# A change to a kernel

A Trainium2 kernel in Tile for eight cores. Each change is traced through the code before it is run; then its result is given, and at the end why.

## The inputs

From the reference program:

~~~python
D_MODEL = 2048
BATCH = 1
SEQ = 256
DEPTH = 1
DEC_BATCH = 1
DEC_SEQ = 256
PAST_LEN = 128
D_MIX = D_MODEL
W_RG = D_MIX // 2
RG_BLOCKS = 4
RG_BS = W_RG // RG_BLOCKS
RG_C = 8.0
CONV_W = 4
CONV_LEFT = 2
GLA_HEADS = 4
GLA_DV = (D_MIX - W_RG) // GLA_HEADS
GLA_DK = GLA_DV // 2
GK_RANK = 16
GATE_NORM = 16.0
CHUNK = 64
D_FF = 4 * D_MODEL
EPS = 1e-6
QK_W = GLA_HEADS * GLA_DK
V_W = GLA_HEADS * GLA_DV
P_IN = 2 * W_RG + 2 * QK_W + 2 * V_W + 2 * GK_RANK
kernel_name = 'hymba_style_rglru_gla_encoder'
_drawn_inputs = setup_float32
def setup_float32(seed: int = 0) -> dict:
    key = jax.random.key(0)
    ks = jax.random.split(key, 32)
    f32 = jnp.float32
    def nrm(k, shape, scale):
        return scale * jax.random.normal(k, shape, f32)
    def gain(k, n):
        return 1.0 + 0.05 * jax.random.normal(k, (DEPTH, n), f32)
    def lam(k):
        u = jax.random.uniform(k, (DEPTH, W_RG), f32, 0.9, 0.999)
        sg = u ** (1.0 / RG_C)
        return jnp.log(sg) - jnp.log1p(-sg)
    return {
        'x_prompt': jax.random.normal(ks[0], (BATCH, SEQ, D_MODEL), f32),
        'x_sample': jax.random.normal(ks[1], (DEC_BATCH, DEC_SEQ, D_MODEL), f32),
        'norm_mix_pre': gain(ks[2], D_MODEL),
        'w_in': nrm(ks[3], (DEPTH, D_MODEL, P_IN), D_MODEL ** -0.5),
        'rg_conv_w': nrm(ks[4], (DEPTH, CONV_W, W_RG), CONV_W ** -0.5),
        'rg_conv_b': nrm(ks[5], (DEPTH, W_RG), 0.02),
        'rg_a_w_fwd': nrm(ks[6], (DEPTH, RG_BLOCKS, RG_BS, RG_BS), RG_BS ** -0.5),
        'rg_a_b_fwd': nrm(ks[7], (DEPTH, W_RG), 0.02),
        'rg_i_w_fwd': nrm(ks[8], (DEPTH, RG_BLOCKS, RG_BS, RG_BS), RG_BS ** -0.5),
        'rg_i_b_fwd': nrm(ks[9], (DEPTH, W_RG), 0.02),
        'rg_lambda_fwd': lam(ks[10]),
        'rg_a_w_bwd': nrm(ks[11], (DEPTH, RG_BLOCKS, RG_BS, RG_BS), RG_BS ** -0.5),
        'rg_a_b_bwd': nrm(ks[12], (DEPTH, W_RG), 0.02),
        'rg_i_w_bwd': nrm(ks[13], (DEPTH, RG_BLOCKS, RG_BS, RG_BS), RG_BS ** -0.5),
        'rg_i_b_bwd': nrm(ks[14], (DEPTH, W_RG), 0.02),
        'rg_lambda_bwd': lam(ks[15]),
        'gla_gk_w_fwd': nrm(ks[16], (DEPTH, GK_RANK, QK_W), GK_RANK ** -0.5),
        'gla_gk_b_fwd': nrm(ks[17], (DEPTH, QK_W), 0.1),
        'gla_gk_w_bwd': nrm(ks[18], (DEPTH, GK_RANK, QK_W), GK_RANK ** -0.5),
        'gla_gk_b_bwd': nrm(ks[19], (DEPTH, QK_W), 0.1),
        'gla_norm': gain(ks[20], GLA_DV),
        'w_out': nrm(ks[21], (DEPTH, D_MIX, D_MODEL), D_MIX ** -0.5),
        'norm_mix_post': gain(ks[22], D_MODEL),
        'norm_ffn_pre': gain(ks[23], D_MODEL),
        'w_up': nrm(ks[24], (DEPTH, D_MODEL, D_FF), D_MODEL ** -0.5),
        'w_down': nrm(ks[25], (DEPTH, D_FF, D_MODEL), D_FF ** -0.5),
        'norm_ffn_post': gain(ks[26], D_MODEL),
    }
def setup_float32(seed=0):
    import zlib
    import numpy as np
    out = dict(_drawn_inputs(seed))
    spreads = {}
    factors = {'rg_a_b_fwd': 40.523,
     'rg_i_b_fwd': 23.885,
     'rg_a_b_bwd': 42.371,
     'rg_i_b_bwd': 21.993,
     'gla_gk_b_fwd': 3.536,
     'gla_gk_b_bwd': 3.623}
    for name, (base, spread) in spreads.items():
        noise = np.random.default_rng([zlib.crc32(name.encode()), seed]).standard_normal(out[name].shape)
        drawn = base * np.exp(spread * noise) if base else spread * noise
        out[name] = __import__('jax').numpy.asarray(drawn.astype(out[name].dtype))
    for name, factor in factors.items():
        out[name] = (out[name] * factor).astype(out[name].dtype)
    return out
def setup_inputs():
    return {k: jnp.asarray(v).astype(jnp.bfloat16) for k, v in setup_float32(0).items()}
~~~

## The kernel

This version passes the check below. Parts that the changes do not touch are left out, as marked.

~~~python
import ml_dtypes
import numpy as np
import concourse.bass as bass
from concourse import mybir
F32 = mybir.dt.float32
BF = mybir.dt.bfloat16
ACT = mybir.ActivationFunctionType
OP = mybir.AluOpType
G8 = [list(range(8))]
D = 2048
EPS = 1e-6
NB = ("core_a", "core_b")
ALL = ("core_a", "core_b", "hbm")
def input_shard_spec():
    s = {
        "rg_conv_w": (None, None, NB),
        "rg_conv_b": (None, NB),
        "gla_gk_w_fwd": (None, None, NB),
        "gla_gk_w_bwd": (None, None, NB),
        "gla_gk_b_fwd": (None, NB),
        "gla_gk_b_bwd": (None, NB),
        "w_up": (None, None, ALL),
# ... lines 23 to 32 left out
    ident = np.eye(128, dtype=np.float32)
# ... lines 34 to 51 left out
def kernel(tc, ins, outs):
    nc = tc.nc
    V, S, P, T, Q = nc.vector, nc.scalar, nc.gpsimd, nc.tensor, nc.sync
    pid = nc.partition_id()
# ... lines 56 to 58 left out
    xs = [ins["x_prompt"], ins["x_sample"]]
    cm_d = nc.inline_tensor(_consts(), name="c_cm")
    ET = mybir.EngineType
    with tc.sbuf_pool(name="sb", bufs=1) as pool, tc.sbuf_pool(name="wk", bufs=2) as wk, \
# ... lines 63 to 65 left out
        def sb(shape, dt, name, tag=None):
            return pool.tile(shape, dt, name=name, tag=tag or name)
        def mm_tile():
            return pm.tile([128, 512], F32, name="mm")
# ... lines 70 to 72 left out
        def prow_load(ap, n):
            nonlocal r0
            prm_ops.append((r0, n, ap))
            r0 += n
            return r0 - n
        def rows(nm):
            return ins[nm][0].rearrange("(m c) -> m c", c=128)
# ... lines 80 to 91 left out
        P.dma_start(out=idt[:], in_=cm_d[:, 0:128])
        cmb = sb([128, 844], BF, "cmb")
        ident, maskX, maskY = idt[:], cmb[:, 128:256], cmb[:, 256:320]
        Z, ZA = cmb[:, 320:456], cmb[:, 456:588]
        w_in = ins["w_in"][0].rearrange("(k p) c -> p k c", p=128)
        def win(off, n, name, eng=Q, split=1):
            t = sb([128, 16, n], BF, name)
            for i in range(split):
                ks = slice(i * 16 // split, (i + 1) * 16 // split)
                eng.dma_start(out=t[:, ks], in_=w_in[:, ks, off])
            return t
# ... lines 103 to 106 left out
        P.dma_start(out=prow[:], in_=ins["norm_mix_pre"][0].rearrange("(r c) -> r c", c=128))
        P.dma_start(out=gkw[0:16, 0, :], in_=ins["gla_gk_w_fwd"][0])
        P.dma_start(out=gkw[16:32, 1, :], in_=ins["gla_gk_w_bwd"][0])
        for i, (a, n, ap) in enumerate(prm_ops):
            (S if i < 3 else P).dma_start(out=prm_r[a // 12][a % 12:a % 12 + n, :], in_=ap)
        rgw = [sb([128, 2, 256], BF, "rgw%d" % i) for i in range(4)]
        def load_rgw(i):
            nm = "rg_%s_w_%s" % (("a", "i")[i % 2], ("fwd", "bwd")[i // 2])
            Q.dma_start(out=rgw[i][:], in_=ins[nm][0, 0].rearrange("(k p) c -> p k c", p=128))
        x_sb = sb([128, 2, D], BF, "x_sb")
        def load_x(s):
            for a in range(2):
                Q.dma_start(out=x_sb[:, a, :], in_=xs[s][0, a * 128:(a + 1) * 128, :], cond=(s_id == s))
        load_x(0)
        load_x(1)
        w_rx = win(bass.ds(n256, 256), 256, "w_rx", S, 2)
        prow2 = sb([18, 128], BF, "prow2")
        Q.dma_start(out=prow2[0:16, :], in_=rows("norm_ffn_pre"))
        Q.dma_start(out=prow2[16:18, :], in_=rows("gla_norm"))
        w_qk = sb([128, 2, 16, 128], BF, "w_q")
        Q.dma_start(out=w_qk[:, 0], in_=w_in[:, :, bass.ds(n128 + 2048, 128)])
        for i in range(4):
            load_rgw(i)
        w_gt = win(bass.ds(n256 + 1024, 256), 256, "w_gt", Q, 2)
        Q.dma_start(out=w_qk[:, 1], in_=w_in[:, :, bass.ds(n128 + 2560, 128)])
        w_q, w_k = w_qk[:, 0], w_qk[:, 1]
        w_g = win(bass.ds(n256 + 4096, 256), 256, "w_g")
        w_v = win(bass.ds(n256 + 3072, 256), 256, "w_v")
        Q.dma_start(out=cmb[:, 128:844], in_=cm_d[:, 128:844])
        wpost = sb([128, 512], BF, "wpost")
        def load_wpost(j):
            Q.dma_start(out=wpost[j::4], in_=ins["norm_mix_post"][0:1, j * 512:(j + 1) * 512].to_broadcast([32, 512]))
        wfin = sb([128, 256], BF, "wfin")
        def load_wfin(j):
            Q.dma_start(out=wfin[j::8], in_=ins["norm_ffn_post"][0:1, j * 256:(j + 1) * 256].to_broadcast([16, 256]))
        xres = sb([128, 2, 512], BF, "xres")
        for s in range(2):
            Q.dma_start(out=xres[s * 64:s * 64 + 64, :, :],
                        in_=xs[s][0, bass.ds(pid * 32, 32), :].rearrange("(h t) (j f) -> (t j) h f", h=2, j=4))
            load_wpost(2 * s)
            load_wpost(2 * s + 1)
        w_o = sb([128, 4, D], BF, "w_o")
        wod = ins["w_out"][0]
        for h in range(2):
            Q.dma_start(out=w_o[:, 2 * h:2 * h + 2, :],
                        in_=wod[bass.ds(n256 + 1024 * h, 256), :].rearrange("(k p) c -> p k c", p=128))
        w_u = sb([128, 16, 1024], BF, "w_u")
        wud = ins["w_up"][0].rearrange("(k p) c -> p k c", p=128)
        def load_wu(eng, c):
            eng.dma_start(out=w_u[:, :, c * 256:(c + 1) * 256], in_=wud[:, :, c * 256:(c + 1) * 256])
        for c in range(2):
            load_wu(Q, c)
            for j in range(4):
                load_wfin(4 * c + j)
        epsb = sb([128, 1], F32, "epsb")
        V.memset(epsb[:], EPS)
        oneb = sb([128, 1], F32, "oneb")
        V.memset(oneb[:], 16.0 + 2.0 ** -19)
        dum = sb([128, 1], F32, "dum")
        S.activation(dum[:], epsb[:], ACT.Abs_reciprocal_sqrt)
        onesf = sb([128, 128], F32, "onesf")
        V.memset(onesf[:], 1.0)
# ... lines 169 to 172 left out
        PC = sb([128, 2, 257], F32, "PC")
# ... lines 174 to 176 left out
        V.memset(xp[:, :, 258:259], 0.0)
        warm = wk.tile([128, D], BF, name="part")
        V.memset(warm[:, 0:512], 0.0)
        pw = mm_tile()
        def warm_up(n):
            for _ in range(n):
                T.matmul(pw[:], warm[:, 0:128], warm[:, 0:512], start=True, stop=True)
        warm_up(4)
        identf = sb([128, 128], F32, "identf")
        V.tensor_copy(identf[:], ident)
        wpT = sb([128, 16], F32, "wpT")
        t0 = ps.tile([128, 16], BF, name="small")
        T.transpose(t0[:], prow[:], ident[0:16, 0:16])
        V.tensor_copy(wpT[:], t0[:])
        warm_up(4)
        xT = sb([128, 16, 256], BF, "xT")
        ss = sb([128, 4], F32, "ss")
        tps = [pm.tile([128, 4, 2, 128], BF, name="mm") for _ in range(4)]
        pl = pt.tile([32, 256], F32, name="tp")
        def squares(a, i):
            junk = wk.tile([128, D], BF, name="part")
            S.activation(junk[:, 0:1024], x_sb[:, a, i * 1024:(i + 1) * 1024], ACT.Square,
                         accum_out=ss[:, 2 * i + a:2 * i + a + 1])
        for a in range(2):
            ts = slice(a * 128, (a + 1) * 128)
            for g in range(4):
                for k in range(4):
                    kk = g * 4 + k
                    T.transpose(tps[g][:, k, a, :], x_sb[:, a, kk * 128:(kk + 1) * 128], ident)
                if g == 3:
                    for k in range(4):
                        kk = g * 4 + k
                        S.activation(xT[:, kk, ts], tps[g][:, k, a, :], ACT.Copy, scale=wpT[:, kk:kk + 1])
                else:
                    V.tensor_tensor(xT[:, g * 4:g * 4 + 4, ts], tps[g][:, :, a, :],
                                    wpT[:, g * 4:g * 4 + 4].unsqueeze(2).to_broadcast([128, 4, 128]), OP.mult)
            if a == 0:
                squares(0, 0)
        for a in range(2):
            ts = slice(a * 128, (a + 1) * 128)
            for k in range(16):
                T.matmul(pl[:, ts], w_lr[:, k, :], xT[:, k, ts], start=(k == 0), stop=(k == 15))
        squares(0, 1)
        squares(1, 0)
        junk = wk.tile([128, D], BF, name="part")
        xh = x_sb[:, 1, 1024:2048]
        V.tensor_tensor_reduce(junk[:, 0:1024], xh, xh, 1.0, 0.0, OP.mult, OP.add, ss[:, 3:4])
        V.tensor_tensor(ss[:, 0:2], ss[:, 0:2], ss[:, 2:4], OP.add)
        rt = sb([128, 2], F32, "rt")
        S.activation(rt[:], ss[:, 0:2], ACT.Abs_reciprocal_sqrt, bias=epsb[:], scale=1.0 / D)
        S.activation(dum[:], epsb[:], ACT.Exp)
        def proj(w, m0, m, ps_out):
            for k in range(16):
                T.matmul(ps_out, w[:, k, m0:m0 + m], xT[:, k, :], start=(k == 0), stop=(k == 15))
        def half(m):
            return slice(m * 256, (m + 1) * 256)
        px = [mm_tile() for _ in range(2)]
        prm = sb([128, 24], F32, "prm")
        def prm_load(i):
            t1 = ps.tile([128, 12], BF, name="small")
            T.transpose(t1[:], prm_r[i][:], ident[0:12, 0:12])
            V.tensor_copy(prm[:, i * 12:i * 12 + 12], t1[:])
        prm_load(0)
        dg = sb([128, 2, 128], F32, "dg")
        rbp = ps.tile([128, 256], F32, name="small")
        for a in range(2):
            V.tensor_scalar(dg[:, a, :], identf[:], rt[:, a:a + 1], None, OP.mult)
        cdg = sb([128, 8, 128], BF, "cdg")
        for i in range(8):
            V.tensor_scalar(cdg[:, i, :], ident, prm[:, i_cw + i:i_cw + i + 1], None, OP.mult)
        for kb in range(2):
            for m in range(2):
                for k in range(kb * 8, kb * 8 + 8):
                    T.matmul(px[m][:, 0:256], w_rx[:, k, m * 128:(m + 1) * 128], xT[:, k, :], start=(k == 0), stop=(k == 15))
                if kb == 1 and m == 0:
                    for a in range(2):
                        T.matmul(rbp[:, a * 128:(a + 1) * 128], onesf[:], dg[:, a, :], start=True, stop=True)
                    rb = sb([128, 256], F32, "rb")
                    V.tensor_copy(rb[:], rbp[:])
# ... lines 256 to 281 left out
        qk = sb([128, 2, 256], F32, "qk")
# ... lines 283 to 290 left out
        Rr = sb([128, 2, 2, 128], F32, "Rr")
# ... lines 292 to 328 left out
        EF = [EF_t[:, i] for i in range(2)]
        FF = [sb([128, 2, 256], BF, "FF%d" % i) for i in range(2)]
        FX = [[sb([128, 128], BF, "FX%d%d" % (i, d)) for d in range(2)] for i in range(2)]
# ... lines 332 to 334 left out
        def factors(i, eng):
            eng.tensor_tensor(FF[i][:], qk[:, i, :].unsqueeze(1).to_broadcast([128, 2, 256]), EF[i], OP.mult)
            for d in range(2):
                blk = 1 - d if i == 0 else d
                eng.tensor_scalar(FX[i][d][:], FF[i][:, d, blk * 128:blk * 128 + 128], cx[:, d, blk:blk + 1], None, OP.mult)
# ... lines 340 to 360 left out
        bsum8 = sb([128, 128], F32, "bsum8")
        V.tensor_copy(bsum8[:], cmb[:, 716:844])
        prm2 = sb([128, 18], F32, "prm2")
        t2_ = ps.tile([128, 18], BF, name="small")
        T.transpose(t2_[:], prow2[:], ident[0:18, 0:18])
        V.tensor_copy(prm2[:], t2_[:])
        wfT = prm2[:, 0:16]
# ... lines 368 to 374 left out
        A = [sb([128, 256], BF, "A%d" % j) for j in range(2)]
        mm = lambda o, l, r: T.matmul(o, l, r, start=True, stop=True)
        def scores(blk):
            qF, kF, qB, kB = [FF[i][:, d, blk * 128:(blk + 1) * 128] for d, i in ((0, 0), (0, 1), (1, 0), (1, 1))]
            pa = pt.tile([128, 192], F32, name="tp")
# ... lines 380 to 384 left out
            t2 = wk.tile([128, 64], BF, name="t2")
# ... lines 386 to 392 left out
        def vproj(a, n=1):
            w = 256 // n
            for i in range(n):
                pv = mm_tile()
                for k in range(16):
                    T.matmul(pv[:, 0:w], xT[:, k, a * 128:(a + 1) * 128], w_v[:, k, i * w:(i + 1) * w],
                             start=(k == 0), stop=(k == 15))
                S.activation(vt[:, a, i * w:(i + 1) * w], pv[:, 0:w], ACT.Copy, scale=rt[:, a:a + 1])
        us = {}
        def rg_u(d, m):
            c = d * 2 + m
            us[d, m] = wk.tile([128, 256], F32, name="u_", bufs=4)
            P.tensor_tensor(us[d, m][:], ix_t[:, c], rs_t[:, c], OP.mult)
        def rg_scan(m):
            for d in range(2):
                u, a_ = us[d, m], a_t[:, d * 2 + m]
                if d == 0:
                    V.tensor_tensor_scan(u[:], a_, u[:], 0.0, OP.mult, OP.add)
                else:
                    V.tensor_tensor_scan(u[:, ::-1], a_[:, ::-1], u[:, ::-1], 0.0, OP.mult, OP.add)
            hm = wk.tile([128, 256], F32, name="hsum")
            V.tensor_tensor(hm[:], us[0, m][:], us[1, m][:], OP.add)
            return hm
        mixT = sb([128, 4, 2, 8, 16], BF, "mixT")
        def tok(ap):
            return ap.rearrange("p (s h t) -> p s h t", s=8, h=2)
        def mix(i):
            return mixT[:, i, :, :, :].rearrange("p h s t -> p s h t")
# ... lines 421 to 436 left out
        po_t = [mm_tile(), pt.tile([128, 256], F32, name="tp")]
        pcsA = [mm_tile() for _ in range(4)] + [pt.tile([128, 256], F32, name="tp")]
        def wout(pcs, h, ks, c):
            lo, hi = ((0, 512), (512, 1024), (1024, 1536), (1536, 1792), (1792, 2048))[c]
            for k in ks:
                T.matmul(pcs[c][:, 0:hi - lo], mixT[:, k, h, :, :].rearrange("p s t -> p (s t)"),
                         w_o[:, k, lo:hi], start=(k == 0), stop=(k == 3))
# ... lines 444 to 452 left out
        pss = ps.tile([128, 256], F32, name="small")
        for m in range(2):
            T.matmul(pss[:], onesb[:], osq[:, m, :], start=(m == 0), stop=(m == 1))
        ro = sb([128, 256], F32, "ro")
        S.activation(ro[:], pss[:], ACT.Abs_reciprocal_sqrt, scale=1.0 / 256, bias=epsb[:])
        for c in range(5):
            wout(pcsA, 0, (1,), c)
# ... lines 460 to 462 left out
        for m in range(2):
            V.tensor_tensor(mix(2 + m), tok(og[:, m, :]), tok(ro[:]), OP.mult)
        w_d = [sb([128, 8, 512], BF, "w_d%d" % c, tag=("w_gt", "w_g", "w_v", "xT")[c]) for c in range(4)]
        wdd = ins["w_down"][0].rearrange("(k p) c -> p k c", p=128)
        def load_wd(eng, c):
            eng.dma_start(out=w_d[c][:], in_=wdd[:, :, c * 512:(c + 1) * 512])
        x1 = sb([128, 4, 256], F32, "x1")
        e2 = sb([128, 4], F32, "e2")
        hall = [sb([128, 4096], BF, "hall%d" % h, tag=("hall0", "rg_all")[h]) for h in range(2)]
        rcvm_t = sb([128, 2, D], BF, "rcvm", tag="w_q")
        uT = sb([128, 8, 2, 256], BF, "uT", tag="x_sb")
        def evac(i, out, in_):
            if i % 2:
                S.copy(out, in_)
            else:
                V.tensor_copy(out, in_)
        def a2a(cc, rcv, part, sem):
            return cc.remote_dma_broadcast_einops(rcv, part, remote_sem=sem,
                                                  rearrange="R (S t) f -> S (R t) f", sizes={"t": 16})
        pieces = ((0, 1), (1, 1), (2, 2))
        def hpiece(h, i):
            q0, nq = pieces[i]
            return hall[h][:, q0 * 1024:(q0 + nq) * 1024].rearrange("p (r f) -> p r f", r=8)
        def keep_warm(n, rhs):
            pw = mm_tile()
            for _ in range(n):
                T.matmul(pw[:], ident, rhs, start=True, stop=True)
        with tc.collective(replica_groups=G8, shared_outs=[rcvm_t[:], hall[0][:], hall[1][:]], sems=11) as cc:
            sems = list(cc.sems)
            pmx = {}
            def mid_sel(h, js):
                if h not in pmx:
                    pmx[h] = [pt.tile([128, 256], F32, name="tp") for _ in range(2)]
                for j in js:
                    for i in range(2):
                        T.matmul(pmx[h][i][:], ZA[:, 3 - j:131 - j], rcvm_t[:, h, j * 512 + i * 256:j * 512 + i * 256 + 256],
                                 start=(j == 0), stop=(j == 3))
            def finish_mid(h):
                s1 = wk.tile([128, 2], F32, name="s1m")
                jk = wk.tile([128, 512], BF, name="jk")
                tm = wk.tile([128, 512], F32, name="tm")
                for i in range(2):
                    S.activation(jk[:, half(i)], pmx[h][i][:], ACT.Square, accum_out=s1[:, i:i + 1])
                    V.tensor_tensor(tm[:, half(i)], pmx[h][i][:], wpost[:, half(i)], OP.mult)
                yield
                pst = ps.tile([128, 1], F32, name="small")
                for i in range(2):
                    T.matmul(pst[:], bsum[:], s1[:, i:i + 1], start=(i == 0), stop=(i == 1))
                r1 = wk.tile([128, 1], F32, name="r1")
                S.activation(r1[:], pst[:], ACT.Abs_reciprocal_sqrt, scale=1.0 / D, bias=epsb[:])
                x1b = wk.tile([128, 512], BF, name="x1b")
                hT = sb([128, 4, 4, 32], BF, "hT%d" % h)
                incs = []
                def xpart(i):
                    q0, nq = pieces[i]
                    cs = slice(q0 * 128, (q0 + nq) * 128)
                    V.scalar_tensor_tensor(x1b[:, cs], tm[:, cs], r1[:], xres[:, h, cs], OP.mult, OP.add)
                xpart(0)
                xpart(1)
                yield
                for i, (q0, nq) in enumerate(pieces):
                    tp = pt.tile([128, 2, 128], BF, name="tp")
                    for q in range(nq):
                        T.transpose(tp[:, q, :], x1b[:, (q0 + q) * 128:(q0 + q + 1) * 128], ident)
                    V.tensor_tensor(hT[:, q0:q0 + nq].rearrange("p q j s -> p q j s"),
                                    tp[:, 0:nq].rearrange("p q (s j) -> p q j s", j=4),
                                    wfT.rearrange("p (j q) -> p q j", j=4)[:, q0:q0 + nq].unsqueeze(3)
                                    .to_broadcast([128, nq, 4, 32]), OP.mult)
                    incs.append(cc.remote_dma_broadcast_einops(
                        hpiece(h, i), hT[:, q0:q0 + nq].rearrange("p q j s -> p (q j s)"),
                        remote_sem=sems[5 + 3 * h + i], repeat="R p f -> S p R f"))
                    if i == 0:
                        xpart(2)
                    yield
                x1h = sb([128, 512], F32, "x1h%d" % h, tag=("qk", "Rr")[h])
                V.scalar_tensor_tensor(x1h[:], tm[:], r1[:], xres[:, h, :], OP.mult, OP.add)
                for s in range(2):
                    for c in range(2):
                        Q.dma_start(out=x1[c::2, h * 2 + s, :], in_=x1h[s * 64:s * 64 + 64, c * 256:(c + 1) * 256])
                yield
                for i in range(3):
                    cc.wait_inc(sems[5 + 3 * h + i], incs[i], acquire=[hpiece(h, i)])
                yield
            def stat_mid():
                s2 = wk.tile([128, 4], F32, name="s2")
                jk = wk.tile([128, 512], BF, name="jk")
                for b in range(4):
                    S.activation(jk[:, 0:256], x1[:, b, :], ACT.Square, accum_out=s2[:, b:b + 1])
                    if b == 1:
                        yield
                yield
                pst2 = ps.tile([128, 4], F32, name="small")
                T.matmul(pst2[:], bsum8[:], s2[:], start=True, stop=True)
                ms = wk.tile([128, 4], F32, name="ms")
                V.tensor_scalar(ms[:], pst2[:], 1.0 / D, EPS, OP.mult, OP.add)
                V.tensor_tensor(ms[:], ms[:], ms[:], OP.mult)
                V.tensor_scalar(e2[:], ms[:], EPS, None, OP.mult)
            fin0 = finish_mid(0)
            part = wk.tile([128, D], BF, name="part")
            incA = []
            cutsA = ((0, 512), (512, 1024), (1024, 1536), (1536, 2048))
            for c in range(5):
                wout(pcsA, 0, (2, 3), c)
                lo, hi = ((0, 512), (512, 1024), (1024, 1536), (1536, 1792), (1792, 2048))[c]
                evac((0, 1, 0, 0, 1)[c], part[:, lo:hi], pcsA[c][:, 0:hi - lo])
                if c != 3:
                    i = len(incA)
                    cs = slice(*cutsA[i])
                    incA.append(a2a(cc, rcvm_t[:, 0, cs], part[:, cs], sems[i]))
            for i in range(4):
                cc.wait_inc(sems[i], incA[i], acquire=[rcvm_t[:, 0, cutsA[i][0]:cutsA[i][1]]])
            partB = wk.tile([128, D], BF, name="part")
            def fillB():
                for c in range(4):
                    pcs = mm_tile()
                    for k in range(4):
                        T.matmul(pcs[:], mixT[:, k, 1, :, :].rearrange("p s t -> p (s t)"),
                                 w_o[:, k, c * 512:(c + 1) * 512], start=(k == 0), stop=(k == 3))
                        if k == 3:
                            evac(0 if c == 0 else 1, partB[:, c * 512:(c + 1) * 512], pcs[:])
                        yield
            fB = fillB()
            def fill(n):
                k = 0
                for _ in fB:
                    k += 1
                    if k == n:
                        return
                keep_warm(n - k, w_o[:, 0, 0:512])
            fill(6)
            mid_sel(0, (0, 1))
            mid_sel(0, (2, 3))
            next(fin0)
            fill(3)
            next(fin0)
            fill(2)
            next(fin0)
            fill(2)
            next(fin0)
            fill(3)
            next(fin0)
            incB = a2a(cc, rcvm_t[:, 1], partB[:], sems[4])
            load_wu(P, 2)
            load_wu(P, 3)
            next(fin0)
            cc.wait_inc(sems[4], incB, acquire=[rcvm_t[:, 1]])
            next(fin0, None)
            def up(pu, h, f, i):
                q0, nq = pieces[i]
                hp = hpiece(h, i)
                for q in range(nq):
                    for j in range(4):
                        T.matmul(pu[:, 0:256], w_u[:, j * 4 + q0 + q, f * 128:(f + 1) * 128],
                                 hp[:, :, q * 128 + j * 32:q * 128 + j * 32 + 32].rearrange("p r (s t) -> p s r t", s=2),
                                 start=(q0 + q + j == 0), stop=(q0 + q + j == 6))
            def up_out(pu, h, f):
                rl = wk.tile([128, 256], F32, name="rl")
                S.activation(rl, pu[:, 0:256], ACT.Relu)
                V.tensor_tensor(uT[:, f, h, :], rl, rl, OP.mult)
            fin1 = finish_mid(1)
            stm = stat_mid()
            pus = [mm_tile() for _ in range(4)]
            fill(3)
            for i in range(2):
                for f in range(4):
                    up(pus[f], 0, f, i)
            mid_sel(1, range(4))
            next(fin1)
            for f in range(4):
                up(pus[f], 0, f, 2)
                up_out(pus[f], 0, f)
                next(fin1)
            next(fin1)
            next(fin1)
            for c in range(4):
                load_wd(P, c)
            for h in range(2):
                if h == 1:
                    next(fin1, None)
                for f in range(4 if h == 0 else 0, 8):
                    pu = mm_tile()
                    for i in range(3):
                        up(pu, h, f, i)
                    up_out(pu, h, f)
                    if h == 1 and f > 4:
                        next(stm, None)
        rcvd_t = [sb([128, 2, D], BF, "rcvd%d" % h, tag=("w_rx", "w_q")[h]) for h in range(2)]
        yall = sb([128, 4, 8, 256], BF, "yall", tag="w_o")
        with tc.collective(replica_groups=G8, shared_outs=[rcvd_t[0][:], rcvd_t[1][:], yall[:]], sems=13) as cc:
            sems = list(cc.sems)
            waits = {}
            pfs = {}
            outd = [outs[i][0].rearrange("(r h t) (j f) -> h (t j) r f", h=2, t=16, j=8) for i in range(2)]
            def down(h, s, hooks):
                part = wk.tile([128, D], BF, name="part")
                b = h * 2 + s
                last = b == 3
                rcv = rcvd_t[h][:, s]
                waits[b] = []
                cuts = ((0, 512), (512, 1024), (1024, 1536), (1536, 1792), (1792, 2048)) if last else \
                    ((0, 512), (512, 1024), (1024, 1536), (1536, 2048))
                sent = 0
                for c, (lo, hi) in enumerate(cuts):
                    pd = mm_tile()
                    for k in range(8):
                        T.matmul(pd[:, 0:hi - lo], uT[:, k, h, s * 128:(s + 1) * 128],
                                 w_d[lo // 512][:, k, lo % 512:lo % 512 + hi - lo], start=(k == 0), stop=(k == 7))
                        if k == 6:
                            for fn in hooks.get(c + 0.5, ()):
                                fn()
                    evac((0, 1, 1, 0, 1)[c] if last else c, part[:, lo:hi], pd[:, 0:hi - lo])
                    if last and c in (1, 3, 4):
                        sem = sems[3 + (1, 3, 4).index(c)]
                        cs = slice(sent, hi)
                        waits[b].append((sem, a2a(cc, rcv[:, cs], part[:, cs], sem), rcv[:, cs]))
                        sent = hi
                    elif not last and c == 3:
                        rv = rcv.rearrange("p (r f) -> p r f", r=8)
                        waits[b].append((sems[b], cc.remote_dma_broadcast_einops(
                            rv, part[:], remote_sem=sems[b],
                            rearrange="R (S t) (j f) -> S (t j) R f", sizes={"t": 16, "j": 8}), rcv))
                    for fn in hooks.get(c, ()):
                        fn()
            def reduce_(b):
                for sem, n_, ap in waits[b]:
                    cc.wait_inc(sem, n_, acquire=[ap])
                rcv = rcvd_t[b // 2][:, b % 2]
                if b == 3:
                    pf = pt.tile([128, 256], F32, name="tp")
                    for j in range(8):
                        T.matmul(pf[:], Z[:, 7 - j:135 - j], rcv[:, j * 256:(j + 1) * 256], start=(j == 0), stop=(j == 7))
                        if j == 3:
                            keep_warm(3, w_d[0][:, 0, :])
                    f_ = pf[:]
                else:
                    ta, tb = [wk.tile([128, 512], F32, name="tm") for _ in range(2)]
                    V.tensor_tensor(ta[:], rcv[:, 0:512], rcv[:, 512:1024], OP.add)
                    V.tensor_tensor(tb[:], rcv[:, 1024:1536], rcv[:, 1536:2048], OP.add)
                    V.tensor_tensor(ta[:], ta[:], tb[:], OP.add)
                    fs = wk.tile([128, 256], F32, name="rl")
                    V.tensor_tensor(fs[:], ta[:, 0:256], ta[:, 256:512], OP.add)
                    f_ = fs[:]
                s1 = wk.tile([128, 1], F32, name="s1")
                jk = wk.tile([128, 512], BF, name="jk")
                S.activation(jk[:, 0:256], f_, ACT.Square, accum_out=s1[:])
                tmf = wk.tile([128, 256], F32, name="tmf")
                V.tensor_tensor(tmf[:], f_, wfin[:], OP.mult)
                pfs[b] = s1, tmf
            def norm(b):
                s1, tmf = pfs[b]
                pst = ps.tile([128, 1], F32, name="small")
                T.matmul(pst[:], bsum8[:], s1[:], start=True, stop=True)
                r1 = wk.tile([128, 1], F32, name="r1")
                S.activation(r1[:], pst[:], ACT.Abs_reciprocal_sqrt, scale=1.0 / D, bias=e2[:, b:b + 1])
                y = wk.tile([128, 256], BF, name="y")
                V.scalar_tensor_tensor(y[:], tmf[:], r1[:], x1[:, b, :], OP.mult, OP.add)
                pfs[b] = y
            def send(b):
                y = pfs[b]
                n_ = 4 if b == 3 else 1
                pfs[b] = []
                for i in range(n_):
                    rw = slice(i * 128 // n_, (i + 1) * 128 // n_)
                    dst = yall[rw, b]
                    pfs[b].append((sems[6 + b + i], cc.remote_dma_broadcast_einops(
                        dst, y[rw, :], remote_sem=sems[6 + b + i], repeat="R p f -> S p R f"), dst, rw))
            def store(b, engs=(Q, S)):
                for i, (sem, n_, dst, rw) in enumerate(pfs[b]):
                    cc.wait_inc(sem, n_, acquire=[dst])
                    engs[i % 2].dma_start(out=outd[b % 2][b // 2][rw], in_=dst)
            L = lambda fn, b: (lambda: fn(b))
# ... lines 734 to 745 left out
~~~

## The check

Each version is built for the chip and then run in the instruction-level simulator with its race detector on. The run must end, and the outputs must be finite and agree with the reference within bounds. A version can fail by a data race, a semaphore race, a deadlock, NaN or inf, wrong values, a read of memory that it has not written, or a refusal by the build. The simulator fills memory that was never written with NaN and refuses most reads of bytes that still belong to an earlier tile. Tile gives a tile its slot at its first write; tiles of one tag take their slots in the order in which the code first writes them, while other ready work may be reordered; a deadlock over slots is found when the kernel is built.

## Change 1, to the kernel above

~~~diff
--- before.py
+++ after.py
@@ -139,10 +139,16 @@
         wfin = sb([128, 256], BF, "wfin")
         def load_wfin(j):
             Q.dma_start(out=wfin[j::8], in_=ins["norm_ffn_post"][0:1, j * 256:(j + 1) * 256].to_broadcast([16, 256]))
-        xres = sb([128, 2, 512], BF, "xres")
+        wpost8 = sb([128, 256], BF, "wpost8")
+        def load_wpost8(j):
+            Q.dma_start(out=wpost8[j::8], in_=ins["norm_mix_post"][0:1, j * 256:(j + 1) * 256].to_broadcast([16, 256]))
+        xres = sb([128, 512], BF, "xres")
+        xres8 = sb([128, 2, 256], BF, "xres8")
         for s in range(2):
-            Q.dma_start(out=xres[s * 64:s * 64 + 64, :, :],
-                        in_=xs[s][0, bass.ds(pid * 32, 32), :].rearrange("(h t) (j f) -> (t j) h f", h=2, j=4))
+            Q.dma_start(out=xres[s * 64:s * 64 + 64, :],
+                        in_=xs[s][0, bass.ds(pid * 32, 16), :].rearrange("t (j f) -> (t j) f", j=4))
+            Q.dma_start(out=xres8[:, s, :],
+                        in_=xs[s][0, bass.ds(pid * 32 + 16, 16), :].rearrange("t (j f) -> (t j) f", j=8))
             load_wpost(2 * s)
             load_wpost(2 * s + 1)
         w_o = sb([128, 4, D], BF, "w_o")
@@ -150,6 +156,8 @@
         for h in range(2):
             Q.dma_start(out=w_o[:, 2 * h:2 * h + 2, :],
                         in_=wod[bass.ds(n256 + 1024 * h, 256), :].rearrange("(k p) c -> p k c", p=128))
+            for j in range(4):
+                load_wpost8(4 * h + j)
         w_u = sb([128, 16, 1024], BF, "w_u")
         wud = ins["w_up"][0].rearrange("(k p) c -> p k c", p=128)
         def load_wu(eng, c):
@@ -177,7 +185,7 @@
         V.memset(xp[:, :, 258:259], 0.0)
         warm = wk.tile([128, D], BF, name="part")
         V.memset(warm[:, 0:512], 0.0)
-        pw = mm_tile()
+        pw = pt.tile([128, 512], F32, name="tp")
         def warm_up(n):
             for _ in range(n):
                 T.matmul(pw[:], warm[:, 0:128], warm[:, 0:512], start=True, stop=True)
@@ -191,7 +199,6 @@
         warm_up(4)
         xT = sb([128, 16, 256], BF, "xT")
         ss = sb([128, 4], F32, "ss")
-        tps = [pm.tile([128, 4, 2, 128], BF, name="mm") for _ in range(4)]
         pl = pt.tile([32, 256], F32, name="tp")
         def squares(a, i):
             junk = wk.tile([128, D], BF, name="part")
@@ -200,27 +207,28 @@
         for a in range(2):
             ts = slice(a * 128, (a + 1) * 128)
             for g in range(4):
+                tps = pm.tile([128, 4, 128], BF, name="mm")
                 for k in range(4):
                     kk = g * 4 + k
-                    T.transpose(tps[g][:, k, a, :], x_sb[:, a, kk * 128:(kk + 1) * 128], ident)
-                if g == 3:
+                    T.transpose(tps[:, k, :], x_sb[:, a, kk * 128:(kk + 1) * 128], ident)
+                if (a, g) in ((0, 3), (1, 2)):
                     for k in range(4):
                         kk = g * 4 + k
-                        S.activation(xT[:, kk, ts], tps[g][:, k, a, :], ACT.Copy, scale=wpT[:, kk:kk + 1])
+                        S.activation(xT[:, kk, ts], tps[:, k, :], ACT.Copy, scale=wpT[:, kk:kk + 1])
                 else:
-                    V.tensor_tensor(xT[:, g * 4:g * 4 + 4, ts], tps[g][:, :, a, :],
+                    E = P if (a, g) == (1, 3) else V
+                    E.tensor_tensor(xT[:, g * 4:g * 4 + 4, ts], tps[:],
                                     wpT[:, g * 4:g * 4 + 4].unsqueeze(2).to_broadcast([128, 4, 128]), OP.mult)
-            if a == 0:
-                squares(0, 0)
         for a in range(2):
             ts = slice(a * 128, (a + 1) * 128)
             for k in range(16):
                 T.matmul(pl[:, ts], w_lr[:, k, :], xT[:, k, ts], start=(k == 0), stop=(k == 15))
-        squares(0, 1)
-        squares(1, 0)
+        for a in range(2):
+            squares(a, 0)
         junk = wk.tile([128, D], BF, name="part")
-        xh = x_sb[:, 1, 1024:2048]
-        V.tensor_tensor_reduce(junk[:, 0:1024], xh, xh, 1.0, 0.0, OP.mult, OP.add, ss[:, 3:4])
+        for a in range(2):
+            xh = x_sb[:, a, 1024:2048]
+            V.tensor_tensor_reduce(junk[:, 0:1024], xh, xh, 1.0, 0.0, OP.mult, OP.add, ss[:, 2 + a:3 + a])
         V.tensor_tensor(ss[:, 0:2], ss[:, 0:2], ss[:, 2:4], OP.add)
         rt = sb([128, 2], F32, "rt")
         S.activation(rt[:], ss[:, 0:2], ACT.Abs_reciprocal_sqrt, bias=epsb[:], scale=1.0 / D)
@@ -480,30 +488,37 @@
             return cc.remote_dma_broadcast_einops(rcv, part, remote_sem=sem,
                                                   rearrange="R (S t) f -> S (R t) f", sizes={"t": 16})
         pieces = ((0, 1), (1, 1), (2, 2))
-        def hpiece(h, i):
+        def a2a8(cc, rcv, part, sem):
+            return cc.remote_dma_broadcast_einops(
+                rcv.rearrange("p (r f) -> p r f", r=8), part, remote_sem=sem,
+                rearrange="R (S t) (j f) -> S (t j) R f", sizes={"t": 16, "j": 8})
+        def hpieceB(q):
+            return hall[1][:, q * 2048:(q + 1) * 2048].rearrange("p (r f) -> p r f", r=8)
+        def hpiece(i):
             q0, nq = pieces[i]
-            return hall[h][:, q0 * 1024:(q0 + nq) * 1024].rearrange("p (r f) -> p r f", r=8)
+            return hall[0][:, q0 * 1024:(q0 + nq) * 1024].rearrange("p (r f) -> p r f", r=8)
         def keep_warm(n, rhs):
             pw = mm_tile()
             for _ in range(n):
                 T.matmul(pw[:], ident, rhs, start=True, stop=True)
-        with tc.collective(replica_groups=G8, shared_outs=[rcvm_t[:], hall[0][:], hall[1][:]], sems=11) as cc:
+        with tc.collective(replica_groups=G8, shared_outs=[rcvm_t[:], hall[0][:], hall[1][:]], sems=10) as cc:
             sems = list(cc.sems)
-            pmx = {}
-            def mid_sel(h, js):
-                if h not in pmx:
-                    pmx[h] = [pt.tile([128, 256], F32, name="tp") for _ in range(2)]
+            pmx = []
+            def mid_sel(js):
+                if not pmx:
+                    pmx[:] = [pt.tile([128, 256], F32, name="tp") for _ in range(2)]
                 for j in js:
                     for i in range(2):
-                        T.matmul(pmx[h][i][:], ZA[:, 3 - j:131 - j], rcvm_t[:, h, j * 512 + i * 256:j * 512 + i * 256 + 256],
+                        T.matmul(pmx[i][:], ZA[:, 3 - j:131 - j], rcvm_t[:, 0, j * 512 + i * 256:j * 512 + i * 256 + 256],
                                  start=(j == 0), stop=(j == 3))
-            def finish_mid(h):
+            def finish_mid():
                 s1 = wk.tile([128, 2], F32, name="s1m")
                 jk = wk.tile([128, 512], BF, name="jk")
                 tm = wk.tile([128, 512], F32, name="tm")
+                S.activation(jk[:, half(0)], pmx[0][:], ACT.Square, accum_out=s1[:, 0:1])
+                V.tensor_tensor_reduce(jk[:, half(1)], pmx[1][:], pmx[1][:], 1.0, 0.0, OP.mult, OP.add, s1[:, 1:2])
                 for i in range(2):
-                    S.activation(jk[:, half(i)], pmx[h][i][:], ACT.Square, accum_out=s1[:, i:i + 1])
-                    V.tensor_tensor(tm[:, half(i)], pmx[h][i][:], wpost[:, half(i)], OP.mult)
+                    V.tensor_tensor(tm[:, half(i)], pmx[i][:], wpost[:, half(i)], OP.mult)
                 yield
                 pst = ps.tile([128, 1], F32, name="small")
                 for i in range(2):
@@ -511,12 +526,12 @@
                 r1 = wk.tile([128, 1], F32, name="r1")
                 S.activation(r1[:], pst[:], ACT.Abs_reciprocal_sqrt, scale=1.0 / D, bias=epsb[:])
                 x1b = wk.tile([128, 512], BF, name="x1b")
-                hT = sb([128, 4, 4, 32], BF, "hT%d" % h)
+                hT = sb([128, 4, 4, 32], BF, "hT0")
                 incs = []
                 def xpart(i):
                     q0, nq = pieces[i]
                     cs = slice(q0 * 128, (q0 + nq) * 128)
-                    V.scalar_tensor_tensor(x1b[:, cs], tm[:, cs], r1[:], xres[:, h, cs], OP.mult, OP.add)
+                    V.scalar_tensor_tensor(x1b[:, cs], tm[:, cs], r1[:], xres[:, cs], OP.mult, OP.add)
                 xpart(0)
                 xpart(1)
                 yield
@@ -529,19 +544,57 @@
                                     wfT.rearrange("p (j q) -> p q j", j=4)[:, q0:q0 + nq].unsqueeze(3)
                                     .to_broadcast([128, nq, 4, 32]), OP.mult)
                     incs.append(cc.remote_dma_broadcast_einops(
-                        hpiece(h, i), hT[:, q0:q0 + nq].rearrange("p q j s -> p (q j s)"),
-                        remote_sem=sems[5 + 3 * h + i], repeat="R p f -> S p R f"))
+                        hpiece(i), hT[:, q0:q0 + nq].rearrange("p q j s -> p (q j s)"),
+                        remote_sem=sems[5 + i], repeat="R p f -> S p R f"))
                     if i == 0:
                         xpart(2)
                     yield
-                x1h = sb([128, 512], F32, "x1h%d" % h, tag=("qk", "Rr")[h])
-                V.scalar_tensor_tensor(x1h[:], tm[:], r1[:], xres[:, h, :], OP.mult, OP.add)
+                x1h = sb([128, 512], F32, "x1h0", tag="qk")
+                V.scalar_tensor_tensor(x1h[:], tm[:], r1[:], xres[:], OP.mult, OP.add)
                 for s in range(2):
                     for c in range(2):
-                        Q.dma_start(out=x1[c::2, h * 2 + s, :], in_=x1h[s * 64:s * 64 + 64, c * 256:(c + 1) * 256])
+                        Q.dma_start(out=x1[c::2, s, :], in_=x1h[s * 64:s * 64 + 64, c * 256:(c + 1) * 256])
                 yield
                 for i in range(3):
-                    cc.wait_inc(sems[5 + 3 * h + i], incs[i], acquire=[hpiece(h, i)])
+                    cc.wait_inc(sems[5 + i], incs[i], acquire=[hpiece(i)])
+                yield
+            def finish_midB():
+                rcv = rcvm_t[:, 1]
+                ta, tb = [wk.tile([128, 512], F32, name="tm") for _ in range(2)]
+                V.tensor_tensor(ta[:], rcv[:, 0:512], rcv[:, 512:1024], OP.add)
+                V.tensor_tensor(tb[:], rcv[:, 1024:1536], rcv[:, 1536:2048], OP.add)
+                V.tensor_tensor(ta[:], ta[:], tb[:], OP.add)
+                s1 = wk.tile([128, 2], F32, name="s1m")
+                jk = wk.tile([128, 512], BF, name="jk")
+                for s in range(2):
+                    S.activation(jk[:, half(s)], ta[:, half(s)], ACT.Square, accum_out=s1[:, s:s + 1])
+                V.tensor_tensor(tb[:].rearrange("p (s f) -> p s f", s=2), ta[:].rearrange("p (s f) -> p s f", s=2),
+                                wpost8[:].unsqueeze(1).to_broadcast([128, 2, 256]), OP.mult)
+                yield
+                pst = ps.tile([128, 2], F32, name="small")
+                T.matmul(pst[:], bsum8[:], s1[:], start=True, stop=True)
+                r1 = wk.tile([128, 2], F32, name="r1m")
+                S.activation(r1[:], pst[:], ACT.Abs_reciprocal_sqrt, scale=1.0 / D, bias=epsb[:])
+                x1b = wk.tile([128, 512], BF, name="x1b")
+                for s in range(2):
+                    V.scalar_tensor_tensor(x1[:, 2 + s, :], tb[:, half(s)], r1[:, s:s + 1], xres8[:, s, :], OP.mult, OP.add)
+                    S.copy(x1b[:, half(s)], x1[:, 2 + s, :])
+                yield
+                hT = sb([128, 2, 8, 2, 16], BF, "hT1")
+                incs = []
+                for q in range(2):
+                    tp = pt.tile([128, 2, 128], BF, name="tp")
+                    for s in range(2):
+                        T.transpose(tp[:, s, :], x1b[:, s * 256 + q * 128:s * 256 + q * 128 + 128], ident)
+                    V.tensor_tensor(hT[:, q], tp[:].rearrange("p s (t j) -> p j s t", j=8),
+                                    wfT.rearrange("p (j q) -> p q j", j=8)[:, q].unsqueeze(2).unsqueeze(3)
+                                    .to_broadcast([128, 8, 2, 16]), OP.mult)
+                    incs.append(cc.remote_dma_broadcast_einops(
+                        hpieceB(q), hT[:, q].rearrange("p j s t -> p (j s t)"),
+                        remote_sem=sems[8 + q], repeat="R p f -> S p R f"))
+                    yield
+                for q in range(2):
+                    cc.wait_inc(sems[8 + q], incs[q], acquire=[hpieceB(q)])
                 yield
             def stat_mid():
                 s2 = wk.tile([128, 4], F32, name="s2")
@@ -557,7 +610,7 @@
                 V.tensor_scalar(ms[:], pst2[:], 1.0 / D, EPS, OP.mult, OP.add)
                 V.tensor_tensor(ms[:], ms[:], ms[:], OP.mult)
                 V.tensor_scalar(e2[:], ms[:], EPS, None, OP.mult)
-            fin0 = finish_mid(0)
+            fin0 = finish_mid()
             part = wk.tile([128, D], BF, name="part")
             incA = []
             cutsA = ((0, 512), (512, 1024), (1024, 1536), (1536, 2048))
@@ -590,8 +643,8 @@
                         return
                 keep_warm(n - k, w_o[:, 0, 0:512])
             fill(6)
-            mid_sel(0, (0, 1))
-            mid_sel(0, (2, 3))
+            mid_sel((0, 1))
+            mid_sel((2, 3))
             next(fin0)
             fill(3)
             next(fin0)
@@ -601,51 +654,61 @@
             next(fin0)
             fill(3)
             next(fin0)
-            incB = a2a(cc, rcvm_t[:, 1], partB[:], sems[4])
+            incB = a2a8(cc, rcvm_t[:, 1], partB[:], sems[4])
             load_wu(P, 2)
             load_wu(P, 3)
             next(fin0)
             cc.wait_inc(sems[4], incB, acquire=[rcvm_t[:, 1]])
             next(fin0, None)
-            def up(pu, h, f, i):
+            def up(pu, f, i):
                 q0, nq = pieces[i]
-                hp = hpiece(h, i)
+                hp = hpiece(i)
                 for q in range(nq):
                     for j in range(4):
                         T.matmul(pu[:, 0:256], w_u[:, j * 4 + q0 + q, f * 128:(f + 1) * 128],
                                  hp[:, :, q * 128 + j * 32:q * 128 + j * 32 + 32].rearrange("p r (s t) -> p s r t", s=2),
                                  start=(q0 + q + j == 0), stop=(q0 + q + j == 6))
+            def upB(pu, f):
+                for q in range(2):
+                    for j in range(8):
+                        T.matmul(pu[:, 0:256], w_u[:, j * 2 + q, f * 128:(f + 1) * 128],
+                                 hpieceB(q)[:, :, j * 32:j * 32 + 32].rearrange("p r (s t) -> p s r t", s=2),
+                                 start=(q + j == 0), stop=(q + j == 8))
             def up_out(pu, h, f):
                 rl = wk.tile([128, 256], F32, name="rl")
                 S.activation(rl, pu[:, 0:256], ACT.Relu)
                 V.tensor_tensor(uT[:, f, h, :], rl, rl, OP.mult)
-            fin1 = finish_mid(1)
+            fin1 = finish_midB()
             stm = stat_mid()
             pus = [mm_tile() for _ in range(4)]
             fill(3)
             for i in range(2):
                 for f in range(4):
-                    up(pus[f], 0, f, i)
-            mid_sel(1, range(4))
+                    up(pus[f], f, i)
             next(fin1)
-            for f in range(4):
-                up(pus[f], 0, f, 2)
-                up_out(pus[f], 0, f)
-                next(fin1)
-            next(fin1)
-            next(fin1)
-            for c in range(4):
-                load_wd(P, c)
-            for h in range(2):
-                if h == 1:
-                    next(fin1, None)
-                for f in range(4 if h == 0 else 0, 8):
+            for f in range(8):
+                if f < 4:
+                    pu = pus[f]
+                    up(pu, f, 2)
+                else:
                     pu = mm_tile()
                     for i in range(3):
-                        up(pu, h, f, i)
-                    up_out(pu, h, f)
-                    if h == 1 and f > 4:
-                        next(stm, None)
+                        up(pu, f, i)
+                up_out(pu, 0, f)
+                if f == 2:
+                    next(fin1)
+                if f == 4:
+                    next(fin1)
+                    next(fin1)
+                    for c in range(4):
+                        load_wd(P, c)
+            next(fin1)
+            for f in range(8):
+                pu = mm_tile()
+                upB(pu, f)
+                up_out(pu, 1, f)
+                if f > 4:
+                    next(stm, None)
         rcvd_t = [sb([128, 2, D], BF, "rcvd%d" % h, tag=("w_rx", "w_q")[h]) for h in range(2)]
         yall = sb([128, 4, 8, 256], BF, "yall", tag="w_o")
         with tc.collective(replica_groups=G8, shared_outs=[rcvd_t[0][:], rcvd_t[1][:], yall[:]], sems=13) as cc:
@@ -677,10 +740,7 @@
                         waits[b].append((sem, a2a(cc, rcv[:, cs], part[:, cs], sem), rcv[:, cs]))
                         sent = hi
                     elif not last and c == 3:
-                        rv = rcv.rearrange("p (r f) -> p r f", r=8)
-                        waits[b].append((sems[b], cc.remote_dma_broadcast_einops(
-                            rv, part[:], remote_sem=sems[b],
-                            rearrange="R (S t) (j f) -> S (t j) R f", sizes={"t": 16, "j": 8}), rcv))
+                        waits[b].append((sems[b], a2a8(cc, rcv, part[:], sems[b]), rcv))
                     for fn in hooks.get(c, ()):
                         fn()
             def reduce_(b):
~~~

### Trace

1. Hunks in the diff's order.
 - Constants: new `wpost8` [128,256] BF with `load_wpost8`; `xres` shrinks to [128,512]; new `xres8` [128,2,256]; new DMAs on Q.
 - `w_out` loop: four `load_wpost8` per `h`.
 - `pw` moves from the `mm` tag of `pm` to the `tp` tag of `pt`.
 - Transpose phase: the four `tps` tiles become one [128,4,128] BF `mm` tile per (a, g). Evacuation goes to S at (0,3) and (1,2), to `P` at (1,3), and to V elsewhere.
 - Squares: S does the low half, V the high half, for both `a`.
 - Helpers: `a2a8`, `hpieceB`, `hpiece(i)`; `sems=11` becomes 10.
 - `finish_mid` serves half 0 only, with one `V.tensor_tensor_reduce` on `pmx[1]`; new `finish_midB` and `upB`; new order of `next` calls; `a2a8` also used in `down`.

2. Constant loads. `load_wpost8(j)` fills partitions j, j+8, ..., 16 rows, matching `to_broadcast([16, 256])`. The calls `4 * h + j` give 0..7, so all 128 partitions are written. `xres` receives (t j) = 16·4 = 64 rows per `s`, two halves making 128. `xres8[:, s, :]` receives (t j) = 16·8 = 128 rows of 256. `pid * 32 + 16` with 16 rows is the second half of the core's 32 tokens. Bytes per partition: `xres` loses 1 KiB, `xres8` adds 1 KiB and `wpost8` adds 512 B, so growth is small. All three are written under these names before the collective reads them.

3. `pw` on `tp`. The tile is 512 F32 = 2048 B, exactly one bank, so the tag does not outgrow its padded slot. `pl` is written after the second `warm_up(4)`. At least two slots must serve the tag, because `pmx` holds two live tiles of it. `pw` has no reader after its last matmul, so its slot can be released.

4. Transpose tiles. Each `tps` is 4·128·2 = 1024 B in one bank. For a=0, g=0 the four transposes write [:,0..3,:], then V reads all of `tps[:]`; no column is unwritten. Tiles follow one another in code order and each is read before its successor in the slot needs it, so the rotation forms no cycle. Shapes agree: out `xT[:, g*4:g*4+4, ts]` is [128,4,128], in0 is [128,4,128], and the broadcast is [128,4,128].

5. Engine of each evacuation. (0,0), (0,1), (0,2), (1,0), (1,1) use V; (0,3), (1,2) use S. At the last trip, (1,3), `E = P if (a, g) == (1, 3) else V` selects `P`, and the head of the kernel binds `P` to `nc.gpsimd`. The operand is `tps[:]`. Where does it live? `tps = pm.tile([128, 4, 128], BF, name="mm")` comes from the pool whose `mm` tiles are the outputs of `T.matmul` and `T.transpose`. The Trainium skill's PSUM page gives TensorE no other output path than PSUM, so `pm` is a PSUM pool even though its opening line is left out. GpSimd is therefore given a PSUM input.

6. Can anything reroute it? The call is on an explicit engine, not on `nc.any`, so no engine choice remains. The same page says GpSimd has no PSUM port and that any GpSimd operation with a PSUM operand fails the back end's verifier. The branch is plain Python and is reached once in every build. Do the other printed `P` computations read PSUM? `P.tensor_tensor(us[d, m][:], ix_t[:, c], rs_t[:, c], OP.mult)` writes a `wk` tile; where `ix_t` and `rs_t` are allocated is left out. The finding stands on (1,3) alone.

7. Squares. `squares(a, 0)` writes `ss` column a (0, 1); the V reduction writes `ss[:, 2 + a:3 + a]` (2, 3). All four columns are filled before `ss[:, 0:2] + ss[:, 2:4]`. Both inputs are `xh`, in SBUF, which is legal on V.

8. `finish_mid`: `V.tensor_tensor_reduce(jk[:, half(1)], pmx[1][:], pmx[1][:], ...)`. `pmx` comes from `pt` and is a matmul target, hence PSUM. Are two tensor inputs from PSUM allowed? The PSUM page says a VectorE instruction may take at most one, and that a second one reads as zeros without error. Then `s1[:, 1:2]` would be 0 on the chip instead of the sum of squares, and `r1` would be too large. The old code used S with one input. This is a second fault: wrong values, or another refusal if the builder tests for it.

9. Semaphores: sems[0..3] for A, [4] for B, [5..7] from `5 + i`, [8], [9] from `8 + q`. That uses all ten of `sems=10`, each for one broadcast and one wait.

10. `finish_midB` order. It yields after the statistics, after `x1b`, after q=0, after q=1, and after the waits: five. The calls are one before the loop, one at f=2, two at f=4, one after the loop: five. The first runs after `cc.wait_inc(sems[4], incB, ...)`, so `rcvm_t[:, 1]` has arrived. The last runs `wait_inc(sems[8 + q], ...)` before any `upB`. The removed `mid_sel(1, range(4))` took no wait with it.

11. Shapes there. `hT[:, q]` is 8·2·16 = 256 elements, matching f = 2048/8 = 256 in `hpieceB`. `wfT` with j=8 gives [128,2,8], and [:, q] is broadcast to [128,8,2,16]. `upB` starts only at q=j=0; `q + j == 8` holds only at q=1, j=7, the last matmul. `w_u` index `j * 2 + q` covers 0..15 once. `x1[:, 2 + s]` is written before `stat_mid` reads b=2, 3.

12. Weighing. The collective's bookkeeping closes throughout. Two operand faults remain. Step 8 may show in the build too. Step 6 is certain on every schedule and is met before any simulation starts: a GpSimd multiply with a PSUM input. The forecast is that the build will refuse the kernel at the (1,3) evacuation.

Verdict before the run: the build refuses it (chance of passing: 3 in 100).

### Result

The version was refused by the build.

~~~text
ValueError: I-296 (InstTensorTensor): ins[0], tensor 'mm_291', is in PSUM, which the Pool engine (nc.gpsimd) cannot read or write, and the compiler refuses it. Issue this instruction on nc.vector or nc.scalar, or give it a tensor in SBUF
~~~

## Trying a fix

Steps 5 and 6 found it: the message's `ins[0]`, PSUM tensor `mm_291`, is `tps[:]` at (1, 3), given to `nc.gpsimd`. VectorE must take that evacuation. Step 8's two-PSUM-input reduction, a separate fault not named in the message, is also cured, through an SBUF copy.

~~~diff
--- before.py
+++ after.py
@@ -217,6 +217,5 @@
                         S.activation(xT[:, kk, ts], tps[:, k, :], ACT.Copy, scale=wpT[:, kk:kk + 1])
                 else:
-                    E = P if (a, g) == (1, 3) else V
-                    E.tensor_tensor(xT[:, g * 4:g * 4 + 4, ts], tps[:],
+                    V.tensor_tensor(xT[:, g * 4:g * 4 + 4, ts], tps[:],
                                     wpT[:, g * 4:g * 4 + 4].unsqueeze(2).to_broadcast([128, 4, 128]), OP.mult)
         for a in range(2):
@@ -517,5 +516,6 @@
                 tm = wk.tile([128, 512], F32, name="tm")
                 S.activation(jk[:, half(0)], pmx[0][:], ACT.Square, accum_out=s1[:, 0:1])
-                V.tensor_tensor_reduce(jk[:, half(1)], pmx[1][:], pmx[1][:], 1.0, 0.0, OP.mult, OP.add, s1[:, 1:2])
+                V.tensor_copy(tm[:, half(1)], pmx[1][:])
+                V.tensor_tensor_reduce(jk[:, half(1)], tm[:, half(1)], tm[:, half(1)], 1.0, 0.0, OP.mult, OP.add, s1[:, 1:2])
                 for i in range(2):
                     V.tensor_tensor(tm[:, half(i)], pmx[i][:], wpost[:, half(i)], OP.mult)
~~~

VectorE may read the one PSUM input, so the refusal goes. The reduction now reads only the float32 copy in `tm`, whose half is rewritten afterwards by the product with `wpost`; tile tracking orders these accesses. No tile, semaphore or byte is added. The left-out slot counts of `pt` and `pm` and the new second-half layout are the remaining risk, and the trace found its counts and shapes closed, so a pass is likely. Chance of passing: 86 in 100.

The patched version passed the check.

The run confirms that the patched version passes the check; it was not run on a chip. The patch cures the refusal. The sentence "VectorE must take that evacuation" before the patch is too strong: the message also offers `nc.scalar` or "a tensor in SBUF". The patch gives up GpSimd's share at (1, 3). The hunk with `tm` was not tested alone.

## Why change 1 failed

The deciding rule is that GpSimd can neither read nor write PSUM; the Trainium skill's PSUM page states it. Before the change only VectorE and ScalarE, which can both read PSUM, evacuated the transposes: `g == 3` went to `S.activation` and every other group to `V.tensor_tensor`.

On a chip. The build refuses this version, so no program exists and nothing reaches a chip.

The trace in hindsight. The forecast was right. Steps 5 and 6 decided it, and they hold. The message settles that `pm` is PSUM, which step 5 inferred because the pool's opening line is left out.

Step 8's second fault rests on the Trainium skill's PSUM page: a VectorE instruction may take at most one tensor input from PSUM. The message does not report it, and no run kept that line with the first fault gone, so what the check makes of it is not shown. The patched version avoids it: `V.tensor_copy` reads `pmx[1]` alone, and the reduction reads the copy in SBUF. The passing run also bears out the simulator side of steps 9 to 11, whose lines it keeps.

To carry over. When a change moves a PSUM evacuation to another engine, check every value that a conditional engine name can take against the memory of each operand, the output included: GpSimd may neither read nor write PSUM, and a VectorE instruction may take at most one tensor input from it.
